# A change to a kernel

A Trainium2 kernel in Tile. Each change is traced through the code before it is run; then its result is given, and at the end why.

## The inputs

From the reference program:

~~~python
D_MODEL = 1024
BATCH = 1
SEQ = 1024
DEPTH = 1
EPS = 1e-6
POOL_WINDOWS = (2, 4, 8, 16)
N_POOL_GROUPS = len(POOL_WINDOWS)
POOL_WIDTH = D_MODEL // 2
POOL_GC = POOL_WIDTH // N_POOL_GROUPS
HEAD_DIM = 64
N_Q_HEADS = (D_MODEL // 2) // HEAD_DIM
N_KV_HEADS = 2
GROUP = N_Q_HEADS // N_KV_HEADS
ATTN_WIDTH = N_Q_HEADS * HEAD_DIM
KV_WIDTH = N_KV_HEADS * HEAD_DIM
WINDOW = 128
BLOCK = 128
NEG_INF = -1e30
ROPE_THETA = 500000.0
ROT_DIM = HEAD_DIM // 4
N_BRANCHES = 2
GATE_WIDTH = N_BRANCHES * D_MODEL
IN_SPLITS = (POOL_WIDTH, POOL_WIDTH + ATTN_WIDTH, POOL_WIDTH + ATTN_WIDTH + KV_WIDTH,
             POOL_WIDTH + ATTN_WIDTH + 2 * KV_WIDTH)
IN_WIDTH = POOL_WIDTH + ATTN_WIDTH + 2 * KV_WIDTH + GATE_WIDTH
D_FF = 4 * D_MODEL
kernel_name = "hybrid_pool_swa_sink_gated_block"
_drawn_inputs = setup_inputs
def setup_inputs(seed: int = 0) -> dict:
    key = jax.random.key(seed)
    ks = jax.random.split(key, 16)
    nrm = jax.random.normal
    f32 = jnp.float32
    def gain(k):
        return 1.0 + 0.1 * nrm(k, (DEPTH, D_MODEL), f32)
    return {
        "x": nrm(ks[0], (BATCH, SEQ, D_MODEL), f32),
        "g_mix_pre": gain(ks[1]),
        "w_in": nrm(ks[2], (DEPTH, D_MODEL, IN_WIDTH), f32) * D_MODEL ** -0.5,
        "b_in": 0.02 * nrm(ks[3], (DEPTH, IN_WIDTH), f32),
        "w_pool": nrm(ks[4], (DEPTH, N_POOL_GROUPS, POOL_GC, POOL_GC), f32) * POOL_GC ** -0.5,
        "pool_scale": 1.0 + 0.1 * nrm(ks[5], (DEPTH, POOL_WIDTH), f32),
        "attn_sinks": 0.5 * nrm(ks[6], (DEPTH, N_Q_HEADS), f32),
        "w_branch_pool": nrm(ks[7], (DEPTH, POOL_WIDTH, D_MODEL), f32) * POOL_WIDTH ** -0.5,
        "w_branch_attn": nrm(ks[8], (DEPTH, ATTN_WIDTH, D_MODEL), f32) * ATTN_WIDTH ** -0.5,
        "w_out": nrm(ks[9], (DEPTH, D_MODEL, D_MODEL), f32) * D_MODEL ** -0.5,
        "g_mix_post": gain(ks[10]),
        "g_mlp_pre": gain(ks[11]),
        "w_up": nrm(ks[12], (DEPTH, D_MODEL, D_FF), f32) * D_MODEL ** -0.5,
        "w_down": nrm(ks[13], (DEPTH, D_FF, D_MODEL), f32) * D_FF ** -0.5,
        "g_mlp_post": gain(ks[14]),
    }
def setup_inputs(seed=0):
    import zlib
    import numpy as np
    out = dict(_drawn_inputs(seed))
    spreads = {}
    factors = {'b_in': 3.3, 'attn_sinks': 8.0}
    for name, (base, spread) in spreads.items():
        noise = np.random.default_rng([zlib.crc32(name.encode()), seed]).standard_normal(out[name].shape)
        drawn = base * np.exp(spread * noise) if base else spread * noise
        out[name] = __import__('jax').numpy.asarray(drawn.astype(out[name].dtype))
    for name, factor in factors.items():
        out[name] = (out[name] * factor).astype(out[name].dtype)
    return out
~~~

## The kernel

This version passes the check below. Parts that the changes do not touch are left out, as marked.

~~~python
import numpy as np
from contextlib import ExitStack
import concourse.bass as bass
import concourse.tile as tile
from concourse import mybir
from concourse._compat import with_exitstack
F32 = mybir.dt.float32
F32R = mybir.dt.float32r
AF = mybir.ActivationFunctionType
ALU = mybir.AluOpType
AX = mybir.AxisListType
P = 128
S = 1024
D = 1024
NT = S // P
NK = D // P
EPS = 1e-6
NEG = -1e30
WINDOWS = (2, 4, 8, 16)
NH = 8
HD = 64
ROT = 16
THETA = 500000.0
F = 4096
NF = F // P
HEAD_ORDER = (0, 4, 1, 5, 2, 6, 3, 7)
SOFT_ORDER = (0, 1, 4, 5, 2, 3, 6, 7)
PASSES = ((0, 0), (0, 1), (1, 0))
C_ID = 0
C_MASK = C_ID + P
C_COS = C_MASK + 2 * P
C_SIN = C_COS + NT * 8
C_CNT = C_SIN + NT * 8
C_N = C_CNT + 16
V_G = 0
V_BU = V_G + 8
V_BG = V_BU + 4
V_PS = V_BG + 16
V_ONE = V_PS + 4
V_N = V_ONE + 1
@with_exitstack
def block_kernel(ctx: ExitStack, tc, xt, x, consts, vecs, sinks, b_qkv, g_post, g_mlp, g_mlp_post,
                 w_qkv, w_u, w_g, w_pool, w_bp, w_ba, w_o, w_up, w_dn, x1_dram, spill, f_dram, out):
    nc = tc.nc
    act, dve, pool, pe = nc.scalar, nc.vector, nc.gpsimd, nc.tensor
    cp = ctx.enter_context(tc.tile_pool(name="cp", bufs=1))
    bcp = ctx.enter_context(tc.tile_pool(name="bcp", bufs=2))
    st = ctx.enter_context(tc.tile_pool(name="st", bufs=3))
    wp = ctx.enter_context(tc.tile_pool(name="wp", bufs=6))
    sp = ctx.enter_context(tc.tile_pool(name="sp", bufs=3))
    psa_pool = tc.tile_pool(name="psa", bufs=1, space=bass.MemoryType.PSUM)
    psum = {"pool": psa_pool.__enter__(), "bufs": {"sc": 1, "at": 3, "mm": 3}}
    z_dram, y_dram, yp_dram = (spill[i:j] for i, j in ((0, 16), (16, 20), (20, 24)))
    cnt = [0]
    def nm(s):
        cnt[0] += 1
        return f"{s}_{cnt[0]}"
    def stage(shape):
        return st.tile([P] + shape, F32, tag="st", name=nm("st"))
    def wslot(shape):
        return wp.tile([P] + shape, F32R, tag="wh", name=nm("wh"))
    yp_pool = tc.tile_pool(name="yy", bufs=4, side="right")
    yy = yp_pool.__enter__()
    ga_ = ctx.enter_context(tc.tile_pool(name="ga", bufs=6))
    ap_pool = tc.tile_pool(name="ap", bufs=1)
    ap_ = ap_pool.__enter__()
    def at(tag, bufs, shape, dt=F32):
        return ap_.tile([P] + shape, dt, tag=tag, name=nm(tag), bufs=bufs)
    def bank(tag, shape=None):
        return psum["pool"].tile([P] + (shape or [512]), F32, tag=tag, name=nm(tag), bufs=psum["bufs"][tag])
    def small(n=8, tag="sm"):
        return sp.tile([P, n], F32, tag=tag, name=nm(tag))
    def flat(t):
        return t.rearrange("p a b -> p (a b)")
    def f32(ap):
        return ap.bitcast(F32)
    def split(hi, lo, src, eng=dve):
        act.copy(hi, src)
        eng.tensor_tensor(lo, src, f32(hi), ALU.subtract)
    def rsqrt(out_r, sums, n):
        s = small()
        act.activation(s[:, :n], sums, AF.Sqrt, scale=1.0 / D, bias=eps)
        ms = small()
        dve.tensor_scalar(ms[:, :n], sums, 1.0 / D, EPS, ALU.mult, ALU.add)
        r = small()
        dve.reciprocal(r[:, :n], s[:, :n])
        t = small()
        if n == 1:
            dve.scalar_tensor_tensor(t[:, :1], r[:, :1], r[:, :1], ms[:, :1], ALU.mult, ALU.mult)
        else:
            dve.tensor_tensor(t[:, :n], r[:, :n], r[:, :n], ALU.mult)
            dve.tensor_tensor(t[:, :n], t[:, :n], ms[:, :n], ALU.mult)
        dve.tensor_scalar(t[:, :n], t[:, :n], -0.5, 1.5, ALU.mult, ALU.add)
        dve.tensor_tensor(out_r, r[:, :n], t[:, :n], ALU.mult)
    ROOT_D = D ** -0.5
    def rsqrt_sum(out_r, a, b, n=1):
        s = small()
        ms = small()
        if n == 1:
            act.activation(s[:, :1], a, AF.Sqrt, bias=b)
            dve.tensor_tensor(ms[:, :1], a, b, ALU.add)
        else:
# ... lines 103 to 114 left out
    cst = cp.tile([P, C_N], F32, name="cst")
    vec = cp.tile([P, V_N], F32, name="vec")
    snk = cp.tile([P, NH], F32, name="snk")
    nsnk = cp.tile([P, NH], F32, name="nsnk")
    r1 = cp.tile([P, NT], F32, name="r1")
    eps = cp.tile([P, 1], F32, name="eps")
    dve.memset(eps, EPS)
    pad = sp.tile([P, 32], F32, name="pad", bufs=1)
    dve.memset(pad, 0.0)
    warm = small(1, "warm")
    act.activation(warm, eps, AF.Identity)
    ident = cst[:, C_ID:C_ID + P]
    from_prev = cst[:, C_MASK:C_MASK + P].bitcast(mybir.dt.uint32)
    own_t = cst[:, C_MASK + P:C_MASK + 2 * P]
    neg = cp.tile([P, 1], F32, name="neg")
    dve.memset(neg, NEG)
    def bcast(src, n):
        t = bcp.tile([P, 1024], F32, tag="bc", name=nm("bc"))
        nc.sync.dma_start(t[:, :n], src.unsqueeze(0).broadcast_to([P, n]))
        return t
    xpool = tc.tile_pool(name="xp", bufs=16, side="right", reuse_waits="tile")
    xp = xpool.__enter__()
    xs_ = []
    wq, wkv = [], []
    nc.sync.dma_start(vec, vecs)
    def mm_q(n, k, bq):
        for j, (xh, h) in enumerate(PASSES):
            pe.matmul(bq, xs_[k][n // 4][:, xh, n % 4 * P:(n % 4 + 1) * P], wq[k][:, h, :],
                      start=k == 0 and j == 0, stop=k == NK - 1 and j == 2)
    def mm_kv(n, k, joint=False):
        for j, (xh, h) in enumerate(PASSES):
            pe.matmul(bkv[n // 2 * 2][:, n % 2, :], xs_[k][n // 4][:, xh, n % 4 * P:(n % 4 + 1) * P],
                      wkv[k // 2][:, h, k % 2, :], start=k == 0 and j == 0 and not (joint and n % 2),
                      stop=k == NK - 1 and j == 2 and not (joint and n % 2 == 0))
    bq01 = bank("sc", [2, 512])
    bq = {0: bq01[:, 0, :], 1: bq01[:, 1, :], 2: bank("mm"), 3: bank("mm")}
    bkv = {0: bank("at", [2, 256]), 2: bank("at", [2, 256])}
    bss = bank("at", [NT])
    sq = at("qkv", 4, [S])
    ones = vec[:, V_ONE:V_ONE + 1]
    for k in range(NK):
        xs = at("s4", 4, [S])
        ws = stage([768])
        if k < 2:
            nc.sync.dma_start(xs[:, :512], xt[k][:, :512])
            nc.sync.dma_start(ws, w_qkv[k])
            nc.sync.dma_start(xs[:, 512:], xt[k][:, 512:])
        else:
            nc.sync.dma_start(xs, xt[k])
            nc.sync.dma_start(ws, w_qkv[k])
        halves_ = [xp.tile([P, 2, 512], F32R, tag="x", name=nm("x")) for _ in range(2)]
        gk = vec[:, V_G + k:V_G + k + 1]
        q = wslot([2, 512]) if k < 6 else ga_.tile([P, 2, 512], F32R, tag="ga", name=nm("wq"))
        if k % 2 == 0:
            wkv.append(ga_.tile([P, 2, 2, 256], F32R, tag="ga", name=nm("wkv")))
        kv = wkv[-1]
        for th, t in enumerate(halves_):
            c = slice(th * 512, (th + 1) * 512)
            act.activation(t[:, 0, :], xs[:, c], AF.Identity, scale=gk)
            dve.scalar_tensor_tensor(t[:, 1, :], xs[:, c], gk, f32(t[:, 0, :]), ALU.mult, ALU.subtract)
            if th == 0:
                split(q[:, 0, :], q[:, 1, :], ws[:, :512])
                split(kv[:, 0, k % 2, :], kv[:, 1, k % 2, :], ws[:, 512:])
        if k == 0:
            act.activation(sq, xs, AF.Square)
        else:
            act.activation(xs, xs, AF.Square)
            (pool if k < NK - 1 else dve).tensor_tensor(sq, sq, xs, ALU.add)
        xs_.append(halves_)
        wq.append(q)
        for n in range(4):
            mm_q(n, k, bq[n])
        for n in range(4):
            mm_kv(n, k, joint=True)
    nc.sync.dma_start(cst, consts)
    nc.sync.dma_start(snk, sinks.unsqueeze(0).broadcast_to([P, NH]))
    bq_b = bcast(b_qkv, 768)
    dve.tensor_scalar(nsnk, snk, -1.0, None, ALU.mult)
    for n in range(NT):
        pe.matmul(bss[:, n:n + 1], sq[:, n * P:(n + 1) * P], ones, start=n == 0, stop=n == NT - 1)
    rsqrt(r1, bss[:, :NT], NT)
    khi = at("khi", 1, [S], F32R)
    klo = at("klo", 1, [S], F32R)
    vs, dvs = {}, {}
    y = [[None, None], [None, None]]
    for th in range(2):
        for kh in range(2):
            y[th][kh] = yy.tile([P, 2, 512], F32, tag="y", name=nm("y"))
    qts = {}
    tfs = {}
    def pre_qkv(n):
        tf = y[1][n - 2].rearrange("p a b -> p (a b)") if n in (2, 3) else at("qkv", 4, [1024])
        tfs[n] = tf
        t = tf[:, :768].rearrange("p (h d) -> p h d", d=HD)
        rn = r1[:, n:n + 1]
        dve.scalar_tensor_tensor(tf[:, :512], bq[n], rn, bq_b[:, :512], ALU.mult, ALU.add)
        dve.scalar_tensor_tensor(tf[:, 512:768], bkv[n // 2 * 2][:, n % 2, :], rn, bq_b[:, 512:768], ALU.mult, ALU.add)
        c = cst[:, C_COS + 8 * n:C_COS + 8 * n + 8].unsqueeze(1).unsqueeze(1).broadcast_to([P, 10, 2, 8])
        s = cst[:, C_SIN + 8 * n:C_SIN + 8 * n + 8].unsqueeze(1).unsqueeze(1).broadcast_to([P, 10, 2, 8])
        rot = t[:, :10, :ROT].rearrange("p h (a b) -> p h a b", a=2)
        a = tf[:, 768:928].rearrange("p (h a b) -> p h a b", a=2, b=8)
        b = sp.tile([P, 10, 2, 8], F32, tag="rb", name=nm("rb"), bufs=1)
        eng = pool if n else dve
        eng.tensor_tensor(a, rot, c, ALU.mult)
        eng.tensor_tensor(b, rot, s, ALU.mult)
        eng.tensor_tensor(rot[:, :, 0, :], a[:, :, 0, :], b[:, :, 1, :], ALU.subtract)
        eng.tensor_tensor(rot[:, :, 1, :], a[:, :, 1, :], b[:, :, 0, :], ALU.add)
    def post_qkv(n):
        tf = tfs[n]
        t = tf[:, :768].rearrange("p (h d) -> p h d", d=HD)
        bt, bk = (bank("at" if n < 2 else "mm") for _ in range(2))
        for m in range(4):
            pe.transpose(bt[:, m * P:(m + 1) * P], tf[:, m * P:(m + 1) * P], ident)
        pe.transpose(bk[:, :P], tf[:, 512:640], ident)
        qt = at("qt", 2, [2, 512], F32R)
        split(qt[:, 0, :], qt[:, 1, :], bt)
        ks = slice(n * P, (n + 1) * P)
        split(khi[:, ks], klo[:, ks], bk[:, :P])
        vt = at("v", 4, [2, 3, HD], F32R)
        pool.memset(f32(vt[:, :, 1, :]), 0.0)
        split(vt[:, 0, ::2, :], vt[:, 1, ::2, :], t[:, 10:12, :], pool)
        vs[n] = vt.rearrange("p l a d -> p l (a d)")
        qts[n] = qt
        if n:
            dt_ = at("dv", 3, [2, 3, HD], F32R)
            dv = tf[:, 768:896].rearrange("p (a d) -> p a d", d=HD)
            pool.tensor_tensor(dv, t[:, 10:12, :], tfs.pop(n - 1)[:, 640:768].rearrange("p (a d) -> p a d", d=HD),
                               ALU.subtract)
            pool.memset(f32(dt_[:, :, 1, :]), 0.0)
            split(dt_[:, 0, ::2, :], dt_[:, 1, ::2, :], dv, pool)
            dvs[n] = dt_.rearrange("p l a d -> p l (a d)")
    scores, soft = {}, {}
    SCALE = HD ** -0.5
    def score(n, g):
        qt = qts[n]
        k0 = max(n - 1, 0) * P
        nk = 2 * P if n else P
        s4 = at("sc4", 4, [4, P])
        if g == 0:
            soft[n] = tuple(sp.tile([P, NH], F32, tag=t, name=nm(t)) for t in ("nmx", "es", "den"))
        nmx = soft[n][0]
        sb = bank("sc", [2, 2, 256])
        with tc.high_priority():
            for i in range(2):
                m = 2 * g + i
                for j, (qx, kx) in enumerate(((0, klo), (1, khi), (0, khi))):
                    for kv in range(2):
                        r = slice(kv * HD, (kv + 1) * HD)
                        pe.matmul(sb[:, kv, i, :nk], qt[r, qx, m * P:(m + 1) * P], kx[r, k0:k0 + nk],
                                  start=j == 0, stop=j == 2)
        heads = sb.rearrange("p a b k -> p (a b) k")
        act.copy(s4, heads[:, :, nk - P:nk])
        prev = heads[:, :, :P] if n else neg.unsqueeze(1).broadcast_to([P, 4, P])
        dve.copy_predicated(s4, from_prev.unsqueeze(1).broadcast_to([P, 4, P]), prev)
        gs = slice(4 * g, 4 * g + 4)
        dve.tensor_reduce(nmx[:, gs], s4, AX.X, ALU.max)
        dve.scalar_tensor_tensor(nmx[:, gs], nmx[:, gs], -SCALE, nsnk[:, gs], ALU.mult, ALU.min)
        scores[n, g] = s4
    probs = {}
    def attend_t(n, g):
        s4 = scores.pop((n, g))
        nmx, es, den = soft[n]
        gs = slice(4 * g, 4 * g + 4)
        dve.tensor_tensor(es[:, gs], snk[:, gs], nmx[:, gs], ALU.add)
        act.activation(es[:, gs], es[:, gs], AF.Exp)
        for j in range(4):
            h = 4 * g + j
            act.activation(s4[:, j], s4[:, j], AF.Exp, scale=SCALE, bias=nmx[:, h:h + 1], accum_out=den[:, h:h + 1])
        dve.tensor_tensor(den[:, gs], den[:, gs], es[:, gs], ALU.add)
        dve.reciprocal(den[:, gs], den[:, gs])
        dve.tensor_tensor(s4, s4, den[:, gs].unsqueeze(2).broadcast_to([P, 4, P]), ALU.mult)
        b = bank("at", [4, P])
        for j in range(4):
            pe.transpose(b[:, j], s4[:, j], ident)
        pt = at("s4", 4, [2, 4, P], F32R)
        split(pt[:, 0], pt[:, 1], b)
        pc = None
        if n:
            pc = at("s4", 4, [2, 4, P], F32R)
            for h in range(2):
                pool.tensor_tensor(pc[:, h], f32(pt[:, h]), own_t.unsqueeze(1).broadcast_to([P, 4, P]), ALU.mult)
        probs[n, g] = pt, pc
    def attend_v(n, g):
        pt, pc = probs.pop((n, g))
        yb = bank("at", [2, P])
        parts = ((vs[n - 1], pt), (dvs[n], pc)) if n else ((vs[0], pt),)
        mms = [(v, p, kv, j) for v, p in parts for kv in range(2) for j in PASSES]
        mms.sort(key=lambda e: (e[1] is pc, e[3][1]))
        for j, (v, p, kv, (vh, ph)) in enumerate(mms):
            pe.matmul(yb.rearrange("p m q -> p (m q)"), v[:, vh, kv * HD:kv * HD + P],
                      p[:, ph, 2 * kv:2 * kv + 2].rearrange("p i q -> p (i q)"), start=j == 0, stop=j == len(mms) - 1)
        c = (n % 4) * P
        act.copy(y[n // 4][g][:, :, c:c + P], yb)
    def attend(n, g):
        attend_t(n, g)
        attend_v(n, g)
    def qkv_tile(n):
        bq[n] = bank("mm")
        if n % 2 == 0:
            bkv[n] = bank("mm", [2, 256])
        for k in range(NK):
            mm_q(n, k, bq[n])
        for k in range(NK):
            mm_kv(n, k)
    rb = bcp.tile([P, 1024], F32, tag="bc", name="rb_all")
    def make_rb():
        for th in range(2):
            b = bank("at")
            for i in range(4):
                n = 4 * th + i
                pe.matmul(b[:, i * P:(i + 1) * P], r1[:, n:n + 1].broadcast_to([P, P]), ident,
                          start=True, stop=True)
            act.copy(rb[:, th * 512:(th + 1) * 512], b)
    def load_w(src, shape):
        ws = stage(shape)
        nc.sync.dma_start(ws, src)
        hi, lo = wslot(shape), wslot(shape)
        split(hi, lo, ws)
        return hi, lo
    def mm_fm(bs, whi, wlo, rhs, nk):
        for k in range(nk):
            for th in range(2):
                for hl in range(2):
                    pe.matmul(bs[th], whi[:, k, :], rhs(k, hl, th), start=k == 0 and hl == 0, stop=False)
            for th in range(2):
                pe.matmul(bs[th], wlo[:, k, :], rhs(k, 0, th), start=False, stop=k == nk - 1)
    def xr(k, hl, th):
        return xs_[k][th][:, hl, :]
    OPERAND = {1: "B11", 2: "B21", 3: "B22", 4: "T4", 5: "T1", 6: "T2", 7: "T3"}
    class Pairs:
        def __init__(self, src, big, result, close_first, close0, close1):
            self.src, self.big, self.result = src, big, result
            self.close_first, self.close0, self.close1 = close_first, close0, close1
            self.X = {n: [None] * 4 for n in OPERAND.values()}
            self.raw, self.w, self.sums, self.f0, self.b1 = {}, {}, {}, {}, {}
        def load(self, f, t=None):
            t = stage([NK, P]) if t is None else t
            nc.sync.dma_start(t, self.src[f])
            self.raw[f] = t
        def operand(self, p, i):
            r0, r1_ = self.raw[2 * p], self.raw.get(2 * p + 1)
            if i in (5, 6, 3):
                if p not in self.sums:
                    self.sums[p] = ga_.tile([P, 2, 4, P], F32, tag="ga", name=nm("ws"))
# ... lines 359 to 369 left out
            else:
                src = r0[:, :4] if i == 1 else r0[:, 4:] if i == 2 else r1_[:, 4:]
            t = self.big([2, 4, P]) if i in (5, 6, 7) and p else wslot([2, 4, P])
            split(t[:, 0], t[:, 1], src)
            self.w[p, i] = t
        def prepare(self, p):
            self.load(2 * p)
            self.operand(p, 1)
            self.operand(p, 2)
        def mm(self, b, p, i, kts=range(4), after=False):
            w, xo = self.w[p, i], self.X[OPERAND[i]]
            for kt in kts:
                for j, (wh, xh) in enumerate(PASSES):
                    pe.matmul(b, w[:, wh, kt, :], xo[kt][:, xh, :], start=not after and kt == 0 and j == 0,
                              stop=kt == 3 and j == 2, skip_group_check=after)
        def m1(self, p, b, f=None):
            self.b1[p] = b
            self.mm(b, p, 1)
            self.f0[p] = self.result() if f is None else f
            act.copy(self.f0[p][:, 512:], b)
        def m2(self, p):
            b = self.b1.pop(p)
            self.mm(b, p, 2, after=True)
            self.close_first(self.f0[p][:, :512], b)
        def rest(self, p, f1, b6, b7, b5, done=(), then=None, b4=None):
            f0 = self.f0.pop(p)
            u2 = f0[:, 512:]
            if 6 not in done:
                self.mm(b6, p, 6)
            dve.tensor_tensor(u2, u2, b6, ALU.add)
            if p in self.b1:
                self.f0[p] = f0
                self.m2(p)
            if 7 not in done:
                self.mm(b7, p, 7)
            v7 = f1[:, 512:] if b4 is None else f1[:, :512]
            dve.tensor_tensor(v7, u2, b7, ALU.add)
            if then:
                then()
            self.mm(b5, p, 5)
            dve.tensor_tensor(f1[:, 512:], v7, b5, ALU.add)
            if b4 is None:
                self.mm(b7, p, 4, after=True)
                dve.tensor_tensor(f1[:, :512], u2, b7, ALU.add)
            else:
                self.mm(b4, p, 4)
                dve.tensor_tensor(v7, v7, b4, ALU.add)
            self.close1(2 * p + 1, f1)
            self.mm(b5, p, 3, after=True)
            dve.tensor_tensor(u2, u2, b5, ALU.add)
            self.close0(2 * p, f0)
    pre_qkv(0)
    pre_qkv(1)
    post_qkv(0)
    score(0, 0)
    score(0, 1)
    post_qkv(1)
    pre_qkv(2)
    pre_qkv(3)
    for n in range(NT):
        if n + 4 < NT:
            qkv_tile(n + 4)
        if n:
            score(n, 1)
        attend(n, 0)
        if n + 1 < NT:
            score(n + 1, 0)
        attend(n, 1)
        if n % 4 == 3:
            for kh in range(2):
                nc.sync.dma_start(y_dram[n // 4 * 2 + kh], flat(y[n // 4][kh]))
        if n == 1:
            make_rb()
        if n + 2 < NT:
            post_qkv(n + 2)
        if n + 4 < NT:
            pre_qkv(n + 4)
    us = {}
    def pool_u(gi):
        whi, wlo = load_w(w_u[gi], [NK, P])
        u = ga_.tile([P, S], F32, tag="ga", name=nm("u"))
        for th in range(2):
            sl = slice(th * 512, (th + 1) * 512)
            b = bank("mm")
            for k in range(NK):
                for j, (xh, h) in enumerate(PASSES):
                    pe.matmul(b, (whi, wlo)[h][:, k, :], xr(k, xh, th), start=k == 0 and j == 0,
                              stop=k == NK - 1 and j == 2)
            dve.tensor_tensor(u[:, sl], b, rb[:, sl], ALU.mult)
        act.activation(u, u, AF.Identity, bias=vec[:, V_BU + gi:V_BU + gi + 1])
        us[gi] = u
    def ar(shape):
        return ga_.tile([P] + shape, F32R, tag="ga", name=nm("ar"))
    wps = stage([4, P])
    nc.sync.dma_start(wps, w_pool)
    wpt = ar([2, 4, P])
    split(wpt[:, 0], wpt[:, 1], wps)
    d = {}
    def pool_in(gi):
        w = WINDOWS[gi]
        u = us[gi]
        src, step = u, 1
        while step < w:
            t = flat(yy.tile([P, 2, 512], F32, tag="y", name=nm("t")))
            dve.tensor_tensor(t[:, step:], src[:, step:], src[:, :S - step], ALU.add)
            dve.tensor_copy(t[:, :step], src[:, :step])
            src, step = t, 2 * step
        dve.scalar_tensor_tensor(u[:, w - 1:], src[:, w - 1:], 1.0 / w, u[:, w - 1:], ALU.mult, ALU.subtract)
        dve.tensor_tensor(src[:, :w - 1], src[:, :w - 1], cst[:, C_CNT:C_CNT + w - 1], ALU.mult)
        dve.tensor_tensor(u[:, :w - 1], src[:, :w - 1], u[:, :w - 1], ALU.subtract)
        dhi, dlo = ar([S]), ar([S])
        split(dhi, dlo, u)
        d[gi] = dhi, dlo
    def pool_mix(gi):
        dhi, dlo = d.pop(gi)
        yt = us.pop(gi)
        for th in range(2):
            sl = slice(th * 512, (th + 1) * 512)
            b = bank("at")
            pe.matmul(b, wpt[:, 0, gi, :], dhi[:, sl], start=True, stop=False)
            pe.matmul(b, wpt[:, 0, gi, :], dlo[:, sl], start=False, stop=False)
            pe.matmul(b, wpt[:, 1, gi, :], dhi[:, sl], start=False, stop=True)
            act.activation(yt[:, sl], b, AF.Identity, scale=vec[:, V_PS + gi:V_PS + gi + 1])
        nc.scalar.dma_start(yp_dram[gi], yt)
    pool_u(3)
    pool_in(3)
    pool_u(2)
    pool_u(1)
    pool_mix(3)
    pool_in(2)
    pool_u(0)
    pool_mix(2)
    pool_in(1)
    pool_in(0)
    ap_pool.__exit__(None, None, None)
    psa_pool.__exit__(None, None, None)
    psum["pool"] = ctx.enter_context(tc.tile_pool(name="ps", bufs=4, space=bass.MemoryType.PSUM,
                                                reuse_waits="tile"))
    psum["bufs"] = {"at": 4, "mm": 4}
    gp_pool = tc.tile_pool(name="gp", bufs=17, reuse_waits="tile")
    gp = gp_pool.__enter__()
    def g32(shape):
        return gp.tile([P] + shape, F32, tag="g", name=nm("g"))
    def gr(shape):
        return gp.tile([P] + shape, F32R, tag="g", name=nm("gr"))
    def gate_first(f, b):
        dve.tensor_tensor(f, b, rb[:, :512], ALU.mult)
    def gate_close(m, f):
        act.activation(f, f, AF.Sigmoid, bias=vec[:, V_BG + m:V_BG + m + 1])
        nc.scalar.dma_start(z_dram[m], f)
    def gate_close0(m, f):
        dve.tensor_tensor(f[:, 512:], f[:, 512:], rb[:, 512:], ALU.mult)
        gate_close(m, f)
    def gate_close1(m, f):
        dve.tensor_tensor(f, f, rb, ALU.mult)
        gate_close(m, f)
    def gate_result():
        return flat(yy.tile([P, 2, 512], F32, tag="y", name=nm("z")))
    gt = Pairs(w_g, ar, gate_result, gate_first, gate_close0, gate_close1)
    for kt in range(4):
        for n, (k, th) in (("B11", (kt, 0)), ("B21", (4 + kt, 0)), ("B22", (4 + kt, 1))):
            gt.X[n][kt] = xs_[k][th]
    def build_gate(kt):
        ab = []
        for k in (kt, 4 + kt):
            t = g32([S]) if kt < 3 else ga_.tile([P, S], F32, tag="ga", name=nm("xr"))
            nc.sync.dma_start(t, xt[k])
            ab.append(t)
        act.activation(ab[0], ab[0], AF.Identity, scale=vec[:, V_G + kt:V_G + kt + 1])
        gb = vec[:, V_G + 4 + kt:V_G + 5 + kt]
        a0, a1, b0, b1 = (t[:, th * 512:(th + 1) * 512] for t in ab for th in range(2))
        dve.tensor_tensor(a0, a1, a0, ALU.subtract)
# ... lines 542 to 544 left out
        for name, src in (("T2", b1), ("T1", a0), ("T3", a1), ("T4", b0)):
            if kt == 3:
                t = xp.tile([P, 2, 512], F32R, tag="x", name=nm(name))
# ... lines 548 to 554 left out
    build_gate(0)
    gt.m1(0, bank("mm"))
    gt.m1(1, bank("mm"))
    build_gate(1)
    pool_mix(1)
# ... lines 560 to 563 left out
    gt.prepare(3)
    gt.m1(2, bank("mm"))
    gt.m2(2)
    build_gate(3)
    gt.prepare(4)
    for p in (3, 4):
        gt.m1(p, bank("mm"), g32([S]))
        gt.m2(p)
    asp = [[None, None], [None, None]]
    def load_attn():
        for kh in range(2):
            for th in range(2):
                ws = stage([2, 512])
                nc.sync.dma_start(flat(ws), y_dram[2 * th + kh])
                hi = xp.tile([P, 2, 512], F32R, tag="x", name=nm("yahi"))
                lo = xp.tile([P, 2, 512], F32R, tag="x", name=nm("yalo"))
                split(hi, lo, ws)
                asp[th][kh] = (hi, lo)
    NG0 = 5
    for p in range(8):
        gt.load(2 * p)
        gt.load(2 * p + 1, g32([NK, P]) if p > 2 else None)
        for i in (6, 7, 5, 4, 3) if p < NG0 else (1, 6, 2, 7, 5, 4, 3):
            gt.operand(p, i)
        tag = "at" if p % 2 == 0 else "mm"
        if p >= NG0:
            gt.m1(p, bank(tag))
        gt.rest(p, gate_result(), bank(tag), bank(tag), bank(tag), then=load_attn if p == 7 else None)
    def gate_load(m):
        t = g32([S])
        nc.sync.dma_start(t, z_dram[m])
        return t
    def branch(w, rhs, z):
        whi, wlo = load_w(w, [4, P])
        bs = [bank("mm"), bank("mm")]
        mm_fm(bs, whi, wlo, rhs, 4)
        for th in range(2):
            sl = slice(th * 512, (th + 1) * 512)
            dve.tensor_tensor(z[:, sl], z[:, sl], bs[th], ALU.mult)
        return z
    za = [branch(w_ba[m], lambda k, hl, th: asp[th][k // 2][hl][:, k % 2, :], gate_load(8 + m)) for m in range(8)]
    ysp = []
    for kt in range(4):
        ws = stage([S])
        nc.sync.dma_start(ws, yp_dram[kt])
        hi = xp.tile([P, S], F32R, tag="x", name=nm("yphi"))
        lo = xp.tile([P, S], F32R, tag="x", name=nm("yplo"))
# ... lines 611 to 613 left out
    def merge(m, zp):
        mt = []
        for th in range(2):
            sl = slice(th * 512, (th + 1) * 512)
            (pool if m < 6 else dve).tensor_tensor(zp[:, sl], zp[:, sl], za[m][:, sl], ALU.add)
            t = ar([2, 512]) if th == 1 and 1 <= m <= 6 else gr([2, 512])
            split(t[:, 0, :], t[:, 1, :], zp[:, sl])
            mt.append(t)
        mg.append(mt)
    wos = []
    def load_wo(k, tile_):
        s_ = stage([D])
        nc.sync.dma_start(s_, w_o[k])
        hi, lo = tile_("wohi"), tile_("wolo")
        split(hi, lo, s_)
        wos.append((hi, lo))
    def wo_early(name):
        return yy.tile([P, D], F32R, tag="y", name=nm(name))
    for m in range(8):
# ... lines 633 to 635 left out
        if m < 7:
            merge(m, zp)
    xpool.__exit__(None, None, None)
    xqpool = tc.tile_pool(name="xq", bufs=4, side="right", reuse_waits="tile")
    xq = xqpool.__enter__()
    opool = tc.tile_pool(name="wo", bufs=12, side="right", reuse_waits="tile")
    wo = opool.__enter__()
    for k in range(2, NK):
# ... lines 644 to 647 left out
        load_wo(k, lambda name: wo.tile([P, D], F32R, tag="wo", name=nm(name)))
    def mean_sq(src_halves, junk_halves):
        a = small(2, "sq")
        for i in range(2):
            act.activation(junk_halves[i], src_halves[i], AF.Square, scale=ROOT_D, accum_out=a[:, i:i + 1])
        b = small()[:, :1]
        dve.tensor_scalar(b, a[:, 0:1], EPS, None, ALU.add)
        r = small(1, "rr")
        rsqrt_sum(r, a[:, 1:2], b)
        return r
    def halves(t):
        return t[:, :512], t[:, 512:]
    hs = [None] * NT
    obs = {}
    def out_mm(n, ks):
        th, i = n // 4, n % 4
        if n not in obs:
            tag = "at" if n in (0,) else "mm"
            obs[n] = bank(tag), bank(tag)
        for k in ks:
            for hl in range(2):
                l = mg[k][th][:, hl, i * P:(i + 1) * P]
                for whl in range(2 - hl):
                    for dj in range(2):
                        pe.matmul(obs[n][dj], l, wos[k][whl][:, dj * 512:(dj + 1) * 512],
                                  start=k == 0 and hl == 0 and whl == 0, stop=k == NK - 1 and hl == 1)
    def out_post(n):
        bs = obs.pop(n)
        xs = stage([D])
        nc.sync.dma_start(xs, x[n])
        t = xq.tile([P, D], F32, tag="x1", name=nm("x1"))
        r = mean_sq(bs, halves(t))
        for dj in range(2):
            sl = slice(dj * 512, (dj + 1) * 512)
            dve.scalar_tensor_tensor(t[:, sl], bs[dj], r, gpost_b[:, sl], ALU.mult, ALU.mult)
        dve.tensor_tensor(t, t, xs, ALU.add)
        nc.sync.dma_start(x1_dram[n], t)
        hs[n] = t, xs
    def out_norm(n):
        t, xs = hs[n]
        r = mean_sq(halves(t), halves(xs))
        dve.scalar_tensor_tensor(t, t, r, gmlp_b, ALU.mult, ALU.mult)
        hs[n] = t
    raw = [None] * 4
    def tr_block(th, k):
        b = bank("at", [4, P])
        for i in range(4):
            pe.transpose(b[:, i, :], hs[4 * th + i][:, k * P:(k + 1) * P], ident)
        return flat(b)
    def build_first():
        for kt in range(4):
            raw[kt] = g32([2, 512])
            for h, name in ((0, "B11"), (1, "B21")):
                b = tr_block(0, 4 * h + kt)
                t = gr([2, 512])
                split(t[:, 0, :], t[:, 1, :], b)
                act.copy(raw[kt][:, h, :], b)
                X[name][kt] = t
    def build_second(kt):
# ... lines 707 to 709 left out
        else:
            tmp = ga_.tile([P, 2, 512], F32, tag="ga", name=nm("tt"))
# ... lines 712 to 718 left out
        for name, src in (("T2", t2), ("T1", r11), ("T3", t3), ("B22", b22), ("T4", r21)):
            if name == "B22":
                t = ar([2, 512])
            else:
                t = (yy.tile([P, 2, 512], F32R, tag="y", name=nm(name)) if kt == 0 else
                     fp.tile([P, 2, 512], F32R, tag="T", name=nm(name)))
            split(t[:, 0, :], t[:, 1, :], src)
            X[name][kt] = t
    def up_close_first(f, b):
        act.activation(f, b, AF.Relu)
    f_odd = {}
    def up_close0(m, f):
        act.activation(f[:, 512:], f[:, 512:], AF.Relu)
        act.activation(f, f, AF.Square)
        def store():
            g = f_odd.pop(m + 1)
            t = g32([2, 512])
            s4 = bcp.tile([P, 1024], F32, tag="bc", name=nm("s4"))[:, :512]
# ... lines 737 to 740 left out
            fd = f_dram[m // 2]
            q = nc.sync if m < NF - 2 else nc.scalar
            q.dma_start(fd[:, 4:6, :], t)
            q.dma_start(fd[:, 0:2, :], f.rearrange("p (a b) -> p a b", b=512))
# ... lines 745 to 747 left out
    def flush():
        while stores:
            stores.pop()()
    def up_close1(m, f):
        act.activation(f, f, AF.Relu)
        act.activation(f, f, AF.Square)
        f_odd[m] = f
        nc.scalar.dma_start(f_dram[m // 2][:, 2:4, :], f.rearrange("p (a b) -> p a b", b=512))
    def up_big(shape):
        return xq.tile([P] + shape, F32R, tag="x1", name=nm("wx"))
    up = Pairs(w_up, up_big, lambda: g32([S]), up_close_first, up_close0, up_close1)
    X = up.X
    for ks in (range(NK - 1), range(NK - 1, NK)):
        out_mm(0, ks)
        out_mm(1, ks)
# ... lines 763 to 765 left out
    out_norm(1)
    for n in range(2, NT):
        if n == 5:
            out_mm(n, range(0))
            build_first()
            out_mm(n, range(0, NK))
        else:
            out_mm(n, range(NK))
        out_post(n)
        out_norm(n)
        if n == 5:
            for p in range(3):
                up.prepare(p)
    opool.__exit__(None, None, None)
    fpool = tc.tile_pool(name="fp", bufs=12, side="right", reuse_waits="tile")
    fp = fpool.__enter__()
    gfin_b = bcast(g_mlp_post, D)
    NP = NF // 2
    NF0 = 5
    A_OF = {1: 0, 7: 1, 2: 2, 4: 3, 5: 4, 6: 5, 3: 6}
    B_OF = {"B11": (0, 0), "B12": (0, 1), "B21": (1, 0), "B22": (1, 1)}
    NS = NF // 4
# ... lines 788 to 790 left out
    def f_block(c, s_):
        return f_rows[s_, c]
    def w_block(name, s_):
        h, dj = B_OF[name]
        return w_rows[s_, h][:, :, dj * 512:(dj + 1) * 512]
    up.prepare(3)
    up.prepare(4)
    up.load(0)
    up.load(1)
    for p in range(4):
        up.m1(p, bank("mm"))
    def first_kt(kt):
        up.mm(b6, 0, 6, (kt,))
        up.mm(b7, 0, 7, (kt,))
    build_second(0)
    up.m2(0)
    up.m1(4, bank("mm"))
    build_second(1)
    up.operand(0, 6)
    up.m2(1)
    b6, b7 = bank("at"), bank("at")
    build_second(2)
    for i in (7, 5, 4, 3):
# ... lines 814 to 822 left out
    def load_pair(p):
        up.load(2 * p)
        up.load(2 * p + 1, g32([NK, P]))
    load_pair(1)
    up.rest(0, ga_.tile([P, S], F32, tag="ga", name="f1_first"), b6, b7, bank("at"), done=(6, 7),
            b4=bank("mm"))
    for p in range(1, NP):
        first = p < NF0
        for i in (6, 7, 5, 4, 3) if first else (1, 6, 2, 7, 5, 4, 3):
            up.operand(p, i)
        tag = "at" if p % 2 == 0 else "mm"
        if p == NP - 1:
            for s_, (ft, wt) in ((0, (stage([2, 512]), stage([2, 512]))), (1, (stage([2, 512]), g32([2, 512]))),
# ... lines 836 to 855 left out
    rpool = tc.tile_pool(name="rp", bufs=24, side="right", reuse_waits="tile")
    rp = rpool.__enter__()
    dl = ctx.enter_context(tc.tile_pool(name="dl", bufs=16, reuse_waits="tile"))
    def acc4(name):
        return [dl.tile([P, 512], F32, tag="acc", name=nm(name), bufs=16) for _ in range(4)]
    def raw_tile():
        return dl.tile([P, 2, 512], F32, tag="raw", name=nm("raw"), bufs=4)
    sq = sp.tile([P, 2, NT], F32, tag="fsq", name="fsq", bufs=1)
    rr = sp.tile([P, NT], F32, tag="frr", name="frr", bufs=1)
    junk = dl.tile([P, 512], F32, tag="junk", name="junk", bufs=1)
    res, xf = {}, {}
    def resident(name, s_):
        t = rp.tile([P, 2, 512], F32, tag="w", name=nm(name))
        nc.sync.dma_start(t, w_block(name, s_))
        res[name, s_] = t
    def streamed(name, s_):
        t = raw_tile()
        nc.sync.dma_start(t, w_block(name, s_))
        return t
# ... lines 875 to 908 left out
    def down_mm(i, s_, bs, after, order):
        for s2, k2, t in order:
            fo, wo_ = opers[i, s2]
            for j, (fh, wh) in enumerate(PASSES):
                pe.matmul(bs[t], fo[fh][:, k2, t * P:(t + 1) * P], wo_[wh][:, k2, :],
                          start=not after and s2 == 0 and k2 == 0 and j == 0,
                          stop=s2 == NS - 1 and k2 == 1 and j == 2, skip_group_check=after)
    def fin_sq(n, dj, v):
        act.activation(junk, v, AF.Square, scale=ROOT_D, accum_out=sq[:, dj, n:n + 1])
    def fin_gain(dj, o, v):
        dve.tensor_tensor(o, v, gfin_b[:, dj * 512:(dj + 1) * 512], ALU.mult)
    def fin_half(n, dj, v):
        fin_sq(n, dj, v)
        fin_gain(dj, v, v)
    def load_x1(n):
        t = rp.tile([P, 2, 512], F32, tag="w", name=nm("xf"))
        nc.sync.dma_start(flat(t), x1_dram[n])
        xf[n] = t
    def add_eps(ns, dj):
        dve.tensor_scalar(sq[:, dj, ns], sq[:, dj, ns], EPS, None, ALU.add)
    def fin_out(n, hv):
        if n not in xf:
            t = stage([2, 512])
            nc.sync.dma_start(flat(t), x1_dram[n])
            xf[n] = t
        for dj in (1, 0):
            o = xf[n][:, dj, :]
            dve.scalar_tensor_tensor(o, hv[dj][n % 4], rr[:, n:n + 1], o, ALU.mult, ALU.add)
            (nc.scalar if dj and n == NT - 1 else nc.sync).dma_start(out[n][:, dj * 512:(dj + 1) * 512], o)
    PRODUCTS = (1, 5, 2, 3, 6, 7, 4)
    LATE = 3
# ... lines 940 to 942 left out
    AHEAD = 2
# ... lines 944 to 1002 left out
    bq = b_in[512:1024].reshape(NH, HD)[list(HEAD_ORDER)].reshape(512)
    def fm(w, nm_):
        kk = w.shape[0] // P
        return c(w.reshape(kk, P, nm_, P).transpose(2, 1, 0, 3))
# ... lines 1007 to 1043 left out
def kernel(**inputs):
# ... lines 1045 to 1048 left out
    for name, arr in _layout(inputs):
        arrays[f"in_{name}_dram"] = np.ascontiguousarray(arr)
        args.append(nc.dram_tensor(f"in_{name}_dram", arr.shape, F32, kind="ExternalInput").ap())
    x1 = nc.dram_tensor("x1_dram", (NT, P, D), F32, kind="Internal").ap()
    spill = nc.dram_tensor("spill_dram", (24, P, S), F32, kind="Internal").ap()
    fd = nc.dram_tensor("f_dram", (NF // 2, P, 7, 512), F32, kind="Internal").ap()
    out = nc.dram_tensor("out_0_dram", (NT, P, D), F32, kind="ExternalOutput").ap()
# ... lines 1056 to 1060 left out
~~~

## The check

Each version is built for the chip and then run in the instruction-level simulator with its race detector on. The run must end, and the outputs must be finite and agree with the reference within bounds. A version can fail by a data race, a semaphore race, a deadlock, NaN or inf, wrong values, a read of memory that it has not written, or a refusal by the build. The simulator fills memory that was never written with NaN and refuses most reads of bytes that still belong to an earlier tile. Tile gives a tile its slot at its first write; tiles of one tag take their slots in the order in which the code first writes them, while other ready work may be reordered; a deadlock over slots is found when the kernel is built.

## Change 1, to the kernel above

~~~diff
--- before.py
+++ after.py
@@ -193,6 +193,7 @@
     for n in range(NT):
         pe.matmul(bss[:, n:n + 1], sq[:, n * P:(n + 1) * P], ones, start=n == 0, stop=n == NT - 1)
     rsqrt(r1, bss[:, :NT], NT)
+    act.activation(warm, r1[:, :1], AF.Exp)
     khi = at("khi", 1, [S], F32R)
     klo = at("klo", 1, [S], F32R)
     vs, dvs = {}, {}
@@ -222,7 +223,7 @@
     def post_qkv(n):
         tf = tfs[n]
         t = tf[:, :768].rearrange("p (h d) -> p h d", d=HD)
-        bt, bk = (bank("at" if n < 2 else "mm") for _ in range(2))
+        bt, bk = bank("at"), bank("at")
         for m in range(4):
             pe.transpose(bt[:, m * P:(m + 1) * P], tf[:, m * P:(m + 1) * P], ident)
         pe.transpose(bk[:, :P], tf[:, 512:640], ident)
@@ -254,14 +255,13 @@
             soft[n] = tuple(sp.tile([P, NH], F32, tag=t, name=nm(t)) for t in ("nmx", "es", "den"))
         nmx = soft[n][0]
         sb = bank("sc", [2, 2, 256])
-        with tc.high_priority():
-            for i in range(2):
-                m = 2 * g + i
-                for j, (qx, kx) in enumerate(((0, klo), (1, khi), (0, khi))):
-                    for kv in range(2):
-                        r = slice(kv * HD, (kv + 1) * HD)
-                        pe.matmul(sb[:, kv, i, :nk], qt[r, qx, m * P:(m + 1) * P], kx[r, k0:k0 + nk],
-                                  start=j == 0, stop=j == 2)
+        for i in range(2):
+            m = 2 * g + i
+            for j, (qx, kx) in enumerate(((0, klo), (1, khi), (0, khi))):
+                for kv in range(2):
+                    r = slice(kv * HD, (kv + 1) * HD)
+                    pe.matmul(sb[:, kv, i, :nk], qt[r, qx, m * P:(m + 1) * P], kx[r, k0:k0 + nk],
+                              start=j == 0, stop=j == 2)
         heads = sb.rearrange("p a b k -> p (a b) k")
         act.copy(s4, heads[:, :, nk - P:nk])
         prev = heads[:, :, :P] if n else neg.unsqueeze(1).broadcast_to([P, 4, P])
@@ -292,7 +292,7 @@
         if n:
             pc = at("s4", 4, [2, 4, P], F32R)
             for h in range(2):
-                pool.tensor_tensor(pc[:, h], f32(pt[:, h]), own_t.unsqueeze(1).broadcast_to([P, 4, P]), ALU.mult)
+                dve.tensor_tensor(pc[:, h], f32(pt[:, h]), own_t.unsqueeze(1).broadcast_to([P, 4, P]), ALU.mult)
         probs[n, g] = pt, pc
     def attend_v(n, g):
         pt, pc = probs.pop((n, g))
@@ -305,25 +305,13 @@
                       p[:, ph, 2 * kv:2 * kv + 2].rearrange("p i q -> p (i q)"), start=j == 0, stop=j == len(mms) - 1)
         c = (n % 4) * P
         act.copy(y[n // 4][g][:, :, c:c + P], yb)
-    def attend(n, g):
-        attend_t(n, g)
-        attend_v(n, g)
-    def qkv_tile(n):
-        bq[n] = bank("mm")
-        if n % 2 == 0:
-            bkv[n] = bank("mm", [2, 256])
-        for k in range(NK):
-            mm_q(n, k, bq[n])
-        for k in range(NK):
-            mm_kv(n, k)
     rb = bcp.tile([P, 1024], F32, tag="bc", name="rb_all")
     def make_rb():
         for th in range(2):
             b = bank("at")
             for i in range(4):
                 n = 4 * th + i
-                pe.matmul(b[:, i * P:(i + 1) * P], r1[:, n:n + 1].broadcast_to([P, P]), ident,
-                          start=True, stop=True)
+                pe.transpose(b[:, i * P:(i + 1) * P], r1[:, n:n + 1].broadcast_to([P, P]), ident)
             act.copy(rb[:, th * 512:(th + 1) * 512], b)
     def load_w(src, shape):
         ws = stage(shape)
@@ -418,48 +406,78 @@
             self.mm(b5, p, 3, after=True)
             dve.tensor_tensor(u2, u2, b5, ALU.add)
             self.close0(2 * p, f0)
-    pre_qkv(0)
-    pre_qkv(1)
-    post_qkv(0)
-    score(0, 0)
-    score(0, 1)
-    post_qkv(1)
-    pre_qkv(2)
-    pre_qkv(3)
-    for n in range(NT):
-        if n + 4 < NT:
-            qkv_tile(n + 4)
-        if n:
-            score(n, 1)
-        attend(n, 0)
-        if n + 1 < NT:
-            score(n + 1, 0)
-        attend(n, 1)
-        if n % 4 == 3:
-            for kh in range(2):
-                nc.sync.dma_start(y_dram[n // 4 * 2 + kh], flat(y[n // 4][kh]))
-        if n == 1:
-            make_rb()
-        if n + 2 < NT:
-            post_qkv(n + 2)
-        if n + 4 < NT:
-            pre_qkv(n + 4)
-    us = {}
-    def pool_u(gi):
-        whi, wlo = load_w(w_u[gi], [NK, P])
-        u = ga_.tile([P, S], F32, tag="ga", name=nm("u"))
-        for th in range(2):
-            sl = slice(th * 512, (th + 1) * 512)
-            b = bank("mm")
-            for k in range(NK):
-                for j, (xh, h) in enumerate(PASSES):
-                    pe.matmul(b, (whi, wlo)[h][:, k, :], xr(k, xh, th), start=k == 0 and j == 0,
-                              stop=k == NK - 1 and j == 2)
-            dve.tensor_tensor(u[:, sl], b, rb[:, sl], ALU.mult)
-        act.activation(u, u, AF.Identity, bias=vec[:, V_BU + gi:V_BU + gi + 1])
-        us[gi] = u
+    us, wu = {}, {}
     def ar(shape):
         return ga_.tile([P] + shape, F32R, tag="ga", name=nm("ar"))
+    def others():
+        for n in range(4, NT):
+            bq[n] = bank("mm")
+            for k in range(NK):
+                mm_q(n, k, bq[n])
+                yield 3 * 0.227
+            if n == NT - 1:
+                wu[3] = load_w(w_u[3], [NK, P])
+            if n % 2 == 0:
+                bkv[n] = bank("mm", [2, 256])
+            for k in range(NK):
+                mm_kv(n, k)
+                yield 3 * 0.12
+            pre_qkv(n)
+        for gi in (3, 2, 1, 0):
+            if gi:
+                wu[gi - 1] = load_w(w_u[gi - 1], [NK, P])
+            whi, wlo = wu.pop(gi)
+            u = ga_.tile([P, S], F32, tag="ga", name=nm("u"))
+            for th in range(2):
+                sl = slice(th * 512, (th + 1) * 512)
+                b = bank("mm")
+                for k in range(NK):
+                    for j, (xh, h) in enumerate(PASSES):
+                        pe.matmul(b, (whi, wlo)[h][:, k, :], xr(k, xh, th), start=k == 0 and j == 0,
+                                  stop=k == NK - 1 and j == 2)
+                    yield 3 * 0.227
+                dve.tensor_tensor(u[:, sl], b, rb[:, sl], ALU.mult)
+            act.activation(u, u, AF.Identity, bias=vec[:, V_BU + gi:V_BU + gi + 1])
+            us[gi] = u
+    stream = others()
+    owed = [0.0]
+    def fill(t):
+        owed[0] += t
+        while owed[0] > 0:
+            c = next(stream, None)
+            if c is None:
+                owed[0] = 0.0
+                return
+            owed[0] -= c
+    half_steps = [(n, g) for n in range(NT) for g in range(2)]
+    with tc.manual_schedule(engines={mybir.EngineType.PE}):
+        pre_qkv(0)
+        pre_qkv(1)
+        pre_qkv(2)
+        pre_qkv(3)
+        fill(5.4)
+        make_rb()
+        post_qkv(0)
+        score(0, 0)
+        fill(1.5)
+        post_qkv(1)
+        score(0, 1)
+        fill(3.0)
+        score(1, 0)
+        fill(3.0)
+        for i, (n, g) in enumerate(half_steps):
+            attend_t(n, g)
+            fill(1.8)
+            if i + 3 < len(half_steps):
+                score(*half_steps[i + 3])
+            if g == 0 and n + 2 < NT:
+                post_qkv(n + 2)
+            fill(2.4)
+            attend_v(n, g)
+            if n % 4 == 3 and g == 1:
+                for kh in range(2):
+                    nc.sync.dma_start(y_dram[n // 4 * 2 + kh], flat(y[n // 4][kh]))
+        fill(1e3)
     wps = stage([4, P])
     nc.sync.dma_start(wps, w_pool)
     wpt = ar([2, 4, P])
@@ -491,13 +509,9 @@
             pe.matmul(b, wpt[:, 1, gi, :], dhi[:, sl], start=False, stop=True)
             act.activation(yt[:, sl], b, AF.Identity, scale=vec[:, V_PS + gi:V_PS + gi + 1])
         nc.scalar.dma_start(yp_dram[gi], yt)
-    pool_u(3)
     pool_in(3)
-    pool_u(2)
-    pool_u(1)
     pool_mix(3)
     pool_in(2)
-    pool_u(0)
     pool_mix(2)
     pool_in(1)
     pool_in(0)
~~~

### Trace

1. Hunks in order.
 - `act.activation(warm, r1[:, :1], AF.Exp)` is added. It touches `warm` and `r1`.
 - `post_qkv` takes both banks from tag `at` for all n. Before, n >= 2 used `mm`.
 - `score` loses `tc.high_priority()`. The matmuls are unchanged.
 - `pc` is computed by `dve` instead of `pool`.
 - `attend` and `qkv_tile` are removed.
 - `make_rb` uses `pe.transpose` instead of `pe.matmul`.
 - `pool_u` is removed. Its work and that of `qkv_tile` move into the generator `others()`. `fill(t)` draws from it in a `tc.manual_schedule` block for PE. `wu` preloads weights through tags `st` and `wh`.
 - The calls are reordered: `score` runs three half steps ahead, and `attend_t` is parted from `attend_v`.
 - The calls `pool_u(3)`, `pool_u(2)`, `pool_u(1)`, `pool_u(0)` that stood between the `pool_in`/`pool_mix` calls are gone. This touches tag `ga`.

2. The Exp warm-up. `r1` is written whole by `rsqrt(r1, bss[:, :NT], NT)` one line above. `warm` is [P, 1] and nothing reads it. The operands are SBUF on ScalarE, and the values are finite and positive. Nothing is wrong here.

3. `make_rb`. The stationary data is `r1[:, n:n+1].broadcast_to([P, P])`, so in[p, j] = r1[p, n]. The Trainium skill (TensorE page) gives a PE transpose as in.T @ identity, so out[j, q] = r1[q, n], as with the matmul. Each `b` gets four 128-column pieces, 512 fp32 in one bank. `ident` comes from `cst`, loaded before. `rb` is written before any `u` multiplication. The values agree.

4. `dve.tensor_tensor(pc[:, h], f32(pt[:, h]), own_t..., ALU.mult)`. All three operands lie in SBUF, start at partition 0, and have shape [P, 4, P]. Both are legal for VectorE, and each half has its own slice of `pc`.

5. Costs of the stream. A q tile costs 8 x 0.681 = 5.448 and kv costs 8 x 0.36 = 2.88, so 8.328 per n. Thresholds: `pre_qkv(4)` is emitted past 8.328, `pre_qkv(5)` past 16.656, `pre_qkv(6)` past 24.984, `pre_qkv(7)` past 33.312. The cumulative fills are 5.4, 6.9, 9.9, 12.9, then 1.8 and 2.4 per half step. So `pre_qkv(4)` comes in the fill to 9.9, `pre_qkv(5)` at i=0 (17.1), `pre_qkv(6)` at i=2 (25.5), `pre_qkv(7)` at i=4 (33.9). `post_qkv(n)` comes at i = 2n-4, that is 4, 6, 8, 10. Each `tfs[n]` exists in time.

6. Does `score` run ahead of its keys? `score(n, 0)` is emitted at i = 2n-3 and `post_qkv(n)` at i = 2n-4: n=2 gives 1 against 0, n=7 gives 11 against 10. At the start, `score(1, 0)` follows `post_qkv(1)`. Keys and queries are always written before they are read.

7. PE is in program order now, so no slot that a PE instruction waits for may need later PE work to be freed.
 - `qt`, 2 slots: `qt` of n=2 at i=0 takes that of n=0, last read by `score(0, 1)`, emitted earlier. `qt` of 3 at i=2 takes that of 1, last read by `score(1, 1)` at i=0.
 - `sc4`, 4 slots: at most three tiles are live once `attend_t(i)` is emitted.
 - `v`, 4 slots: at step n, `post_qkv(n + 2)` needs `vs[n-2]` free; its last reader is `attend_v(n-1, 1)`, one step back.
 - `dv`, 3 slots: n, n+1, n+2 are live.
 - `s4`, 4 slots: two tiles per half step, freed by `attend_v` of that step.
 - `nmx`, `es`, `den`, 3 slots: `score(2, 0)` at i=1 brings the third.
 - `qkv`, 4 slots: `sq`, tf0, tf1, tf4; tf5 takes `sq`'s, tf6 tf0's (last read in `post_qkv(1)`), tf7 tf1's (last read in `post_qkv(2)`).
 No cycle appears among these tags.

8. PSUM. Tag `mm` with 3 slots: bq2, bq3, bq4, bkv4, bq5, bq6, bkv6, bq7, then the u banks. bkv4 needs bq2 or bq3 freed, which `pre_qkv(2)` and `pre_qkv(3)` do on VectorE. bq6 comes after `pre_qkv(5)` is emitted. Tag `at` with 3 slots: bkv0, bkv2, bss, the two rb banks, bt and bk, then one each for transposes and outputs. All are evacuated by instructions emitted before the next request. The single `sc` tile is emptied by `act.copy` and `copy_predicated` into a free `sc4` slot.

9. Tag `wh`, 6 slots: `wq[0]` to `wq[5]`. `wu[3] = load_w(w_u[3], [NK, P])` comes after all eight `mm_q(7, k)`, the last readers. Then `wu[2]` and `wu[1]` fill six; `wu[0]` is requested at gi=1, after gi=3's matmuls. The slots suffice.

10. Tag `ga`: `ga_ = ctx.enter_context(tc.tile_pool(name="ga", bufs=6))`. In the QKV phase four `wkv` tiles and `wq[6]`, `wq[7]` fill it. Their last readers are the matmuls of n=7, before any `u`. In the stream, `u = ga_.tile([P, S], F32, tag="ga", ...)` is written for gi = 3, 2, 1, 0. `fill(1e3)` exhausts the stream inside the block, so all four `u` are first written in code before anything after it. Does any get freed in the meantime? `us[gi] = u` is popped only in `pool_mix`, whose `act.activation(yt[:, sl], ...)` and `nc.scalar.dma_start(yp_dram[gi], yt)` are the last accesses. Four slots stay held: u3, u2, u1, u0.

11. What follows: `wpt = ar([2, 4, P])` takes the fifth slot, and `pool_mix` reads it down to gi=0. `pool_in(3)` then runs `dhi, dlo = ar([S]), ar([S])` and `split(dhi, dlo, u)`. `act.copy` first writes `dhi`, the sixth slot. `eng.tensor_tensor(lo, src, ...)` first writes `dlo`, a seventh tile. Which of the six can be released? u3 is the source of this very subtract and the destination of `pool_mix(3)`. u2, u1, u0 wait for `pool_mix(2)`, `pool_mix(1)`, `pool_mix(0)`. `wpt` and `dhi` are read by `pool_mix(3)`, whose second matmul reads `dlo`. So `dlo` waits for a slot that only instructions dependent on `dlo`, or on later `ga` tiles, can release.

12. Could reordering save it? First writes within a tag keep code order, so `dlo` of gi=3 cannot go ahead of u0, nor can the tiles of `pool_in(2)` go ahead of `dlo`. In the old order only u3 preceded `wpt`, `dhi`, `dlo`; u2 and u1 made six, and u0 came after `pool_mix(3)` had released three. The diff removes that interleaving and leaves `bufs=6`.

13. Weighing. The attention part, its banks and its look-ahead close. The shortage in tag `ga` arises on every schedule: seven tiles must be live together in six slots. Such a cycle is found when the kernel is built, before values or races can be judged. The forecast is a deadlock over slots at `dlo` in `pool_in(3)`.

Verdict before the run: it deadlocks (chance of passing: 3 in 100).

### Result

The version deadlocked.

~~~text
DeadlockException: Deadlock detected!
Tile bc_598_3979 (needed by I-3980, InstDMACopy from kernel.py::133) is waiting for a slot of tag 'bc' of pool 'bcp' (bufs=2); all of that tag's slots are held by bc_597_3977, rb_all_470.
Tile ar_274_2012 (needed by I-2014, InstTensorTensor from kernel.py::79) is waiting for a slot of tag 'ga' of pool 'ga' (bufs=6); all of that tag's slots are held by ar_268_1993, ar_273_2011, u_161_1151, u_196_1394, u_226_1618, u_251_1818.
Tile wh_327_2251 (needed by I-2252, InstTensorCopy from kernel.py::78) is waiting for a slot of tag 'wh' of pool 'wp' (bufs=6); all of that tag's slots are held by wh_292_2086, wh_293_2089, wh_295_2094, wh_296_2097, wh_298_2102, wh_299_2105.
Tile st_345_2372 (needed by I-2373, InstDMACopy from kernel.py::340) is waiting for a slot of tag 'st' of pool 'st' (bufs=3); all of that tag's slots are held by st_326_2249, st_337_2306, st_344_2370.
If the tiles on a line above must be live at the same time, raise bufs= for their tag or give some of them another tag.
  line 1070, in kernel: with tile.TileContext(nc) as tc:
~~~

## Trying a fix

Steps 10 to 12 found this fault. In the `ga` line, `ar_274` is `dlo` of `pool_in(3)`; the holders are `ar_268` (`wpt`), `ar_273` (`dhi`) and `u_161`, `u_196`, `u_226`, `u_251`, the four `u`. Only u0 must come later, after `pool_mix(3)`.

~~~diff
--- before.py
+++ after.py
@@ -424,5 +424,7 @@
                 yield 3 * 0.12
             pre_qkv(n)
-        for gi in (3, 2, 1, 0):
+        yield from pool_us((3, 2, 1))
+    def pool_us(gis):
+        for gi in gis:
             if gi:
                 wu[gi - 1] = load_w(w_u[gi - 1], [NK, P])
@@ -513,4 +515,6 @@
     pool_mix(3)
     pool_in(2)
+    for _ in pool_us((0,)):
+        pass
     pool_mix(2)
     pool_in(1)
~~~

At `dlo` of gi=3, `ga` then holds u3, u2, u1, `wpt`, `dhi` and `dlo`: six. `pool_mix(3)` frees three, `pool_in(2)` takes two and u0 the sixth. Later requests follow the order of the passing kernel. No space is added, and `wu[0]` is still loaded at gi=1. The message shows no waiting attention tag; a race or a value fault hidden by the deadlock is the remaining risk. Chance of passing: 86 in 100.

The patched version passed the check.

The run confirms that the patched version closes the shortage in `ga`; it was not run on a chip. The patch cures the fault for the check and takes u0's matmuls out of what `fill` draws for the last half steps. "Only u0 must come later" is too strong: a seventh `ga` slot would also end this wait, though its space is untested.

## Why change 1 failed

The rule comes from the section on the check and from the message: a tile gets its slot at first write, first writes of one tag keep code order, and a full tag waits. In the original kernel the interleaving protected these lines: `pool_u(0)` came after `pool_mix(3)` had released three tiles, so at most six tiles had to be live together.

On a chip. The build stops while the instructions are being ordered, so no program exists and nothing reaches a chip.

The trace in hindsight. The forecast was right. Steps 10 and 11 decided it, counting four `u`, `wpt` and `dhi` as holders and `dlo` as the seventh tile.

Step 12 is false where it says "In the old order only u3 preceded `wpt`, `dhi`, `dlo`": there `wpt = ar([2, 4, P])` stood before `pool_in(3)` but after `pool_u`'s definition, ahead of the call `pool_u(3)`. The order was `wpt`, u3, `dhi`, `dlo`, u2, u1, still six. Step 1 likewise says the four calls "stood between the `pool_in`/`pool_mix` calls"; `pool_u(3)` stood ahead of them all. Step 10 is false where it says that `fill(1e3)` exhausts the stream: the fills before it sum to 12.9 + 16 x 4.2 = 80.1, and the first fill of i=15 already brings the sum to 77.7, past the stream's 33.312 + 43.584 = 76.896. So `fill(1e3)` finds it empty. The count of four `u` tiles is not affected.

The attention changes cleared in steps 2 to 9 also stand in the patched version, which settles those doubts for the check.

To carry over. When producers that were interleaved with their consumers are all moved ahead of them, list the first writes of the shared tag in the new code order. At each first write, count the tile being written and the earlier tiles whose last use cannot run before that write or before a later first write of the tag, and compare the peak with `bufs`.
